# A change to a kernel

A Trainium2 kernel in Tile. Each change is traced through the code before it is run; then its result is given, and at the end why.

## The inputs

From the reference program:

~~~python
D_MODEL = 2048
BATCH = 1
SEQ = 256
DEPTH = 1
GDN_HEADS = 8
GDN_DK = 128
GDN_DV = 128
GDN_CONV = 4
GDN_CHUNK = 64
FOX_HEADS = 8
FOX_DH = 128
FOX_BLOCK = 128
MEM_LEN = 256
MEM_HEADS = 4
MEM_DH = 256
D_FF = 4 * D_MODEL
N_BRANCH = 3
EPS = 1e-6
GDN_QK = GDN_HEADS * GDN_DK
GDN_V = GDN_HEADS * GDN_DV
GDN_QKV = 2 * GDN_QK + GDN_V
FOX_W = FOX_HEADS * FOX_DH
MEM_W = MEM_HEADS * MEM_DH
IN_SPLITS = (GDN_QKV, GDN_V, GDN_HEADS, GDN_HEADS, FOX_W, FOX_W, FOX_W, FOX_HEADS, MEM_W, N_BRANCH * D_MODEL)
D_IN = 2 * GDN_QK + 2 * GDN_V + 2 * GDN_HEADS + 3 * FOX_W + FOX_HEADS + MEM_W + N_BRANCH * D_MODEL
kernel_name = "hybrid_gdn_fox_memory_block"
_drawn_inputs = setup_inputs
def setup_inputs(seed: int = 0) -> dict:
    key = jax.random.key(seed)
    ks = jax.random.split(key, 24)
    L, D = DEPTH, D_MODEL
    nrm = lambda k, shape, fan_in: jax.random.normal(k, shape, jnp.float32) * (fan_in ** -0.5)
    gain = lambda k, shape: 1.0 + 0.02 * jax.random.normal(k, shape, jnp.float32)
    a_log = jnp.log(jax.random.uniform(ks[5], (L, GDN_HEADS), jnp.float32, 1.0, 16.0))
    dt = jnp.exp(jax.random.uniform(ks[6], (L, GDN_HEADS), jnp.float32, np.log(1e-3), np.log(1e-1)))
    dt_bias = dt + jnp.log(-jnp.expm1(-dt))
    return {
        "x": jax.random.normal(ks[0], (BATCH, SEQ, D), jnp.float32),
        "mem": jax.random.normal(ks[1], (BATCH, MEM_LEN, D), jnp.float32),
        "g_mix": gain(ks[2], (L, D)),
        "w_in": nrm(ks[3], (L, D, D_IN), D),
        "conv_w": nrm(ks[4], (L, GDN_CONV, GDN_QKV), GDN_CONV),
        "a_log": a_log,
        "dt_bias": dt_bias,
        "gdn_norm_g": gain(ks[7], (L, GDN_DV)),
        "fox_b_f": jax.random.uniform(ks[8], (L, FOX_HEADS), jnp.float32, 1.0, 4.0),
        "fox_q_norm": gain(ks[9], (L, FOX_DH)),
        "fox_k_norm": gain(ks[10], (L, FOX_DH)),
        "g_mem": gain(ks[11], (L, D)),
        "w_mem_kv": nrm(ks[12], (L, D, 2 * MEM_W), D),
        "mem_q_norm": gain(ks[13], (L, MEM_DH)),
        "mem_k_norm": gain(ks[14], (L, MEM_DH)),
        "w_up_gdn": nrm(ks[15], (L, GDN_V, D), GDN_V),
        "w_up_fox": nrm(ks[16], (L, FOX_W, D), FOX_W),
        "w_up_mem": nrm(ks[17], (L, MEM_W, D), MEM_W),
        "w_out": nrm(ks[18], (L, D, D), D),
        "g_mlp": gain(ks[19], (L, D)),
        "w_ff1": nrm(ks[20], (L, D, D_FF), D),
        "w_ff2": nrm(ks[21], (L, D_FF, D), D_FF),
    }
def setup_inputs(seed=0):
    import zlib
    import numpy as np
    out = dict(_drawn_inputs(seed))
    spreads = {}
    factors = {'g_mix': 4.197,
     'gdn_norm_g': 8.0,
     'fox_q_norm': 8.0,
     'fox_k_norm': 8.0,
     'g_mem': 8.0,
     'mem_q_norm': 8.0,
     'mem_k_norm': 8.0,
     'g_mlp': 3.354}
    for name, (base, spread) in spreads.items():
        noise = np.random.default_rng([zlib.crc32(name.encode()), seed]).standard_normal(out[name].shape)
        drawn = base * np.exp(spread * noise) if base else spread * noise
        out[name] = __import__('jax').numpy.asarray(drawn.astype(out[name].dtype))
    for name, factor in factors.items():
        out[name] = (out[name] * factor).astype(out[name].dtype)
    return out
~~~

## The kernel

This version passes the check below.

~~~python
from contextlib import ExitStack
import numpy as np
import concourse.bass as bass
import concourse.tile as tile
from concourse import mybir
from concourse._compat import with_exitstack
F32 = mybir.dt.float32
F32R = mybir.dt.float32r
AF = mybir.ActivationFunctionType
ALU = mybir.AluOpType
AX = mybir.AxisListType
P = 128
D = 2048
S = 256
KT = D // P
H = 8
DFF = 4 * D
EPS = 1e-6
NEG = -1e30
C_GX, C_GM, C_GL, C_CONV = 0, 16, 32, 48
C_GDN, C_FQ, C_FK, C_MQ, C_MK, C_BIAS, C_ALOG = 144, 145, 146, 147, 149, 151, 152
NPK = 153
K_ID, K_ONE, K_GMASK, K_FMASK, K_M32, K_TBD, K_PBD, K_EV, K_OD, K_RST = (
    0, 128, 256, 640, 1024, 1152, 1156, 1160, 1161, 1162)
NCST = K_RST + 256
N4, N2, NT = 22, 7, 4
NWF, NHI, NLO = 4, 5, 5
XB = 3
PRI = 100
@with_exitstack
def body(ctx: ExitStack, tc: tile.TileContext, I, out, dbg=None):
    nc = tc.nc
    cp = ctx.enter_context(tc.tile_pool(name="cp", bufs=1))
    wp = ctx.enter_context(tc.tile_pool(name="wp", bufs=3))
    s4 = ctx.enter_context(tc.tile_pool(name="s4", bufs=N4))
    s2p = ctx.enter_context(tc.tile_pool(name="s2p", bufs=N2))
    tp = ctx.enter_context(tc.tile_pool(name="tp", bufs=2))
    sp = ctx.enter_context(tc.tile_pool(name="sp", bufs=1))
    pacc = ctx.enter_context(tc.tile_pool(name="pacc", bufs=4, space=bass.MemoryType.PSUM))
    psm = ctx.enter_context(tc.tile_pool(name="psm", bufs=4, space=bass.MemoryType.PSUM))
    dr = ctx.enter_context(tc.tile_pool(name="dr", bufs=1, space=bass.MemoryType.DRAM))
    cnt = [0]
    def nm(s):
        cnt[0] += 1
        return f"{s}{cnt[0]}"
    def t4(name, shape=(P, 4, 256), dt=F32):
        return s4.tile(list(shape), dt, tag="s4", name=nm(name))
    def t2(name, shape=(P, 2, 256), dt=F32):
        return s2p.tile(list(shape), dt, tag="s2", name=nm(name))
    class Blocks:
        def __init__(self, name, n=8, dt=F32):
            self.t = [t4(name, dt=dt) for _ in range(n // 4)]
        def __getitem__(self, k):
            if isinstance(k, slice):
                return self.t[k.start // 4][:, k.start % 4:k.start % 4 + k.stop - k.start, :]
            return self.t[k // 4][:, k % 4, :]
    class Split:
        def __init__(self, name, n=8):
            self.h, self.l = Blocks(name + "h", n, F32R), Blocks(name + "l", n, F32R)
        def __call__(self, k):
            return self.h[k], self.l[k]
    class Pairs:
        def __init__(self, name, n):
            self.t = [t4(name, (P, 2, 2, 256), F32R) for _ in range(n // 2)]
        def __call__(self, k):
            t = self.t[k // 2]
            return t[:, k % 2, 0, :], t[:, k % 2, 1, :]
        def both(self, k):
            return self.t[k // 2][:, k % 2].rearrange("p a t -> p (a t)")
    def sm():
        return psm.tile([P, 512], F32, tag="sm", name=nm("sm"))
    def acc():
        return pacc.tile([P, 512], F32, tag="acc", name=nm("acc"))
    def tap(name, ap):
        if dbg is not None and name in dbg:
            nc.sync.dma_start(dbg[name], ap)
    mm = nc.tensor.matmul
    V, A, G = nc.vector, nc.scalar, nc.gpsimd
    pk = cp.tile([P, NPK], F32, name="pk")
    cst = cp.tile([P, NCST], F32, name="cst")
    nc.sync.dma_start(pk, I["pk"])
    ident = cst[:, K_ID:K_ID + 128]
    ones = cst[:, K_ONE:K_ONE + 128]
    pwt = cp.tile([P, 4], F32, name="pwt")
    for i, e in enumerate((-0.5, 0.5, -1.0)):
        G.memset(pwt[:, i:i + 1], e)
    def power(o, a, e):
        i = {-0.5: 0, 0.5: 1, -1.0: 2}[e]
        q = o.shape[0]
        n = o.shape[1]
        G.tensor_tensor(o, a, pwt[:q, i:i + 1].to_broadcast([q, n]), ALU.pow)
    bg = []
    def spawn(gen):
        bg.append(gen)
        return gen
    def spawn_now(gen):
        next(spawn(gen))
    def tick():
        for g in list(bg):
            if next(g, 0) == 0:
                bg.remove(g)
    def finish(gen):
        while gen in bg:
            if next(gen, 0) == 0:
                bg.remove(gen)
    def wtile(n=2048):
        return wp.tile([P, n], F32, tag="wf", name=nm("wf"), bufs=NWF)
    def split_half(w, i):
        n = w.shape[1] // 2
        c = w[:, i * n:i * n + n]
        hi = wp.tile([P, n], F32R, tag="whi", name=nm("whi"), bufs=NHI)
        lo = wp.tile([P, n], F32R, tag="wlo", name=nm("wlo"), bufs=NLO)
        A.copy(hi, c)
        V.tensor_tensor(lo, c, hi.bitcast(F32), ALU.subtract)
        return hi, lo
    def weights(src, ahead=PRI):
        with tc.high_priority(ahead):
            w = wtile(src.shape[1])
            nc.sync.dma_start(w, src)
            return [split_half(w, i) for i in range(2)]
    def gemm_a(srcs, act, evac, first=None, final=False):
        ps = [acc(), acc()]
        nk = len(srcs) * 4
        for c, src in enumerate(srcs):
            parts = weights(src) if first is None else first[c]
            order = [(k4, tb) for k4 in range(4) for tb in range(2)]
            if final and c == len(srcs) - 1:
                order.sort(key=lambda o: o[1])
            for k4, tb in order:
                k = c * 4 + k4
                xh, xl = act(k)
                wh, wl = (t[:, k4 % 2 * 512:k4 % 2 * 512 + 512] for t in parts[k4 // 2])
                t = slice(tb * 128, tb * 128 + 128)
                mm(ps[tb], xh[:, t], wh, start=(k == 0), stop=False)
                mm(ps[tb], xh[:, t], wl, start=False, stop=False)
                mm(ps[tb], xl[:, t], wh, start=False, stop=(k == nk - 1))
                if final and k == nk - 1:
                    evac(tb, ps[tb])
            tick()
        for tb in range(2):
            if not final:
                with tc.high_priority(PRI + 50):
                    evac(tb, ps[tb])
    def mm3(o, wh, wl, xh, xl, first, last):
        mm(o, wh, xh, start=first, stop=False)
        mm(o, wl, xh, start=False, stop=False)
        mm(o, wh, xl, start=False, stop=last)
    def gemm_b(srcs, act, dst):
        t = t2("lo")
        for f, src in enumerate(srcs):
            ps = acc()
            parts = weights(src)
            for k in range(KT):
                wh, wl = (t_[:, k % 8 * 128:k % 8 * 128 + 128] for t_ in parts[k // 8])
                ops = [(ps, wh, act.both(k)), (ps[:, 0:256], wl, act(k)[0])]
                if k == KT - 1:
                    ops.reverse()
                for i, (o, w, x) in enumerate(ops):
                    mm(o, w, x, start=(k == 0 and i == 0), stop=(k == KT - 1 and i == 1))
            tick()
            A.copy(t[:, f, :], ps[:, 256:512])
            V.tensor_tensor(dst[:, f, :], ps[:, 0:256], t[:, f, :], ALU.add)
    def gemm_b2(srcs, act, dst):
        t = t2("lo")
        ps = [acc(), acc()]
        with tc.high_priority(PRI):
            w = [wtile(src.shape[1]) for src in srcs]
            for w_, src in zip(w, srcs):
                nc.sync.dma_start(w_, src)
            halves = [[split_half(w_, i) for w_ in w] for i in range(2)]
        for k in range(KT):
            ops = []
            for f in range(2):
                wh, wl = (t_[:, k % 8 * 128:k % 8 * 128 + 128] for t_ in halves[k // 8][f])
                ops.append((f, ps[f], wh, act.both(k)))
                ops.append((f, ps[f][:, 0:256], wl, act(k)[0]))
            ops = ops[0::2] + ops[1::2] if k < KT - 1 else ops[1::2] + ops[0::2]
            for i, (f, o, w_, x) in enumerate(ops):
                mm(o, w_, x, start=(k == 0 and i < 2), stop=(k == KT - 1 and i >= 2))
            if k % 8 == 7:
                tick()
        for f in range(2):
            A.copy(t[:, f, :], ps[f][:, 256:512])
            V.tensor_tensor(dst[:, f, :], ps[f][:, 0:256], t[:, f, :], ALU.add)
    def turned(src, n=4):
        a = s2p.tile([P, 4, n, 32], F32, tag="turn", name=nm("ta"), bufs=NT)
        V.transpose(a, src.rearrange("p (c i b) -> p b c i", b=4, i=32))
        d = dr.tile([P, 4, n * 32], F32, tag=f"turn{n}", bufs=4, name=nm("turn"))
        nc.sync.dma_start(d, a.rearrange("p b c r -> p b (c r)"))
        b = s2p.tile([P, 4, n * 32], F32, tag="turn", name=nm("tb"), bufs=NT)
        nc.sync.dma_start(b, d.rearrange("(a q) b x -> (q b) a x", a=4))
        return b.rearrange("p a (c r) -> p c a r", c=n)
    def in_32(ap):
        return ap.rearrange("p c (a r) -> p c a r", a=4)
    def load_T(src, q):
        xt = t4("xt")
        nc.sync.dma_start(xt, src[:, q * 4:q * 4 + 4, :])
        return xt
    def split_scaled(dst, xt, q, gcol, rows=None, ks=range(4)):
        for k in ks:
            g = pk[:, gcol + q * 4 + k:gcol + q * 4 + k + 1]
            h, l = dst(q * 4 + k)
            if rows is None:
                A.activation(h, xt[:, k, :], AF.Copy, scale=g)
                V.scalar_tensor_tensor(l, xt[:, k, :], g, h.bitcast(F32), ALU.mult, ALU.subtract)
            else:
                V.scalar_tensor_tensor(xt[:, k, :], xt[:, k, :], g, rows, ALU.mult, ALU.mult)
                A.copy(h, xt[:, k, :])
                V.tensor_tensor(l, xt[:, k, :], h.bitcast(F32), ALU.subtract)
    def row_stats(name, src):
        ss = sp.tile([P, 2, 2], F32, name=nm(name))
        for tb in range(2):
            for i in range(2):
                xt = t4("xs", (P, 1024))
                nc.sync.dma_start(xt, src[tb][:, i * 1024:i * 1024 + 1024])
                A.activation(xt, xt, AF.Square, accum_out=ss[:, tb, i:i + 1])
            yield 1
        st = sp.tile([P, 2], F32, name=nm(name))
        V.tensor_reduce(st, ss, AX.X, ALU.add)
        V.tensor_scalar(st, st, 1.0 / D, EPS, ALU.mult, ALU.add)
        power(rstd[name], st, -0.5)
        yield 1
    rstd = {n: sp.tile([P, 2], F32, name="rstd_" + n) for n in ("m", "x")}
    rstd_m, rstd_x = rstd["m"], rstd["x"]
    rbc = cp.tile([P, 256], F32, name="rbc")
    mact, hact = Split("m", 16), Pairs("h", 16)
    xt0, w0 = t4("xt"), wtile()
    first = [[]]
    for i in range(2):
        nc.sync.dma_start(xt0[:, 2 * i:2 * i + 2, :], I["memT"][:, 2 * i:2 * i + 2, :])
        nc.sync.dma_start(w0[:, i * 1024:i * 1024 + 1024], I["w_kv"][0, 0][:, i * 1024:i * 1024 + 1024])
    for i in range(2):
        split_scaled(mact, xt0, 0, C_GM, ks=(2 * i, 2 * i + 1))
        first[0].append(split_half(w0, i))
    for q in range(1, 4):
        split_scaled(mact, load_T(I["memT"], q), q, C_GM)
        first.append(weights(I["w_kv"][0, q], 0))
    def prep_x():
        nc.sync.dma_start(cst, I["cst"])
        yield 1
        for _ in row_stats("m", I["mem"]):
            yield 1
        for _ in row_stats("x", I["x"]):
            yield 1
        pr = sm()
        for tb in range(2):
            dg = tp.tile([P, 128], F32, tag="dg", name=nm("dg"), bufs=1)
            V.tensor_scalar(dg, ident, rstd_x[:, tb:tb + 1], None, ALU.mult)
            mm(pr[:, tb * 128:tb * 128 + 128], ones, dg, start=True, stop=True)
        A.copy(rbc, pr[:, :256])
        yield 1
        for q in range(4):
            xt = load_T(I["xT"], q)
            for i in range(2):
                split_scaled(hact, xt, q, C_GX, rbc, ks=(2 * i, 2 * i + 1))
                yield 1
    gq = cp.tile([P, 3], F32, name="gq")
    V.tensor_scalar(gq[:, 0:1], pk[:, C_FQ:C_FQ + 1], 128 ** -0.5, None, ALU.mult)
    V.tensor_scalar(gq[:, 1:3], pk[:, C_MQ:C_MQ + 2], 256 ** -0.5, None, ALU.mult)
    def head_scale(ps, rs, nh, dh, f2):
        sc = {} if rs is None else {"scale": rs}
        f = tp.tile([P, 4], F32, tag="hnf", name=nm("hnf"), bufs=4)
        sq = t2("sq", (P, 512))
        if nh == 2:
            for h in range(2):
                A.activation(sq[:, h * dh:h * dh + dh], ps[:, h * dh:h * dh + dh], AF.Square, **sc,
                             accum_out=f[:, h:h + 1])
        else:
            A.activation(sq, ps, AF.Square, **sc)
            V.tensor_reduce(f[:, :nh], sq.rearrange("p (h d) -> p h d", h=nh), AX.X, ALU.add)
        V.tensor_scalar(f[:, :nh], f[:, :nh], 1.0 / dh, EPS, ALU.mult, ALU.add)
        power(f2, f[:, :nh], -0.5)
        if rs is not None:
            V.tensor_scalar(f2, f2, rs, None, ALU.mult)
    def heads_T(n, dst, tb, gains):
        pt = turned(n)
        yield 1
        yield 1
        ng = len(gains)
        for gi, g in enumerate(gains):
            A.activation(in_32(dst[:, gi:4:ng, tb * 128:tb * 128 + 128]), pt[:, gi:4:ng], AF.Copy, scale=g)
    def key_T(ps, rs, nh, dh, dst, tb, gains):
        f2 = tp.tile([P, 4], F32, tag="hnf2", name=nm("hnf2"), bufs=4)[:, :nh]
        head_scale(ps, rs, nh, dh, f2)
        n = t2("hn", (P, 512))
        V.tensor_tensor(n.rearrange("p (h d) -> p h d", h=nh), ps.rearrange("p (h d) -> p h d", h=nh),
                        f2.unsqueeze(2).to_broadcast([P, nh, dh]), ALU.mult)
        yield 1
        yield from heads_T(n, dst, tb, gains)
    def query_T(ps, rs, nh, dh, dst, tb, gains, f2):
        head_scale(ps, rs, nh, dh, f2)
        yield from heads_T(ps, dst, tb, gains)
    def split(o_h, o_l, ps):
        A.copy(o_h, ps)
        V.tensor_tensor(o_l, ps, o_h.bitcast(F32), ALU.subtract)
    kTm = [t4("kTm") for _ in range(2)]
    vm = [t4("vm", (P, 2, 512)) for _ in range(2)]
    bg_prep = spawn(prep_x())
    for g in range(2):
        def ev(tb, ps, g=g):
            spawn_now(key_T(ps, rstd_m[:, tb:tb + 1], 2, 256, kTm[g], tb,
                            [pk[:, C_MK + i:C_MK + i + 1] for i in range(2)]))
        gemm_a([I["w_kv"][g, c] for c in range(4)], mact, ev, first if g == 0 else None)
    for g in range(2):
        def ev(tb, ps, g=g):
            A.activation(vm[g][:, tb, :], ps, AF.Copy, scale=rstd_m[:, tb:tb + 1])
        gemm_a([I["w_kv"][2 + g, c] for c in range(4)], mact, ev)
    finish(bg_prep)
    qTm = [t4("qTm") for _ in range(2)]
    fqm = sp.tile([P, 2, 4], F32, name="fqm")
    oM = Split("oM")
    def mem_attn(h):
        pl = sm()
        for tb in range(2):
            for d in range(2):
                c = h % 2 * 2 + d
                mm(pl[:, tb * 256:tb * 256 + 256], qTm[h // 2][:, c, tb * 128:tb * 128 + 128],
                   kTm[h // 2][:, c, :], start=(d == 0), stop=(d == 1))
        L = t2("Lm", (P, 2, 2, 128))
        small = lambda n: tp.tile([P, 2], F32, tag=n, name=nm(n))
        mx, sv, rs = small("mmx"), small("msv"), small("mrs")
        V.tensor_reduce(mx, pl.rearrange("p (b k) -> p b k", b=2), AX.X, ALU.max, negate=True)
        V.tensor_tensor(mx, mx, fqm[:, :, h], ALU.mult)
        for tb in range(2):
            c = slice(tb * 256, tb * 256 + 256)
            A.activation(L[:, :, tb, :], pl[:, c].rearrange("p (b k) -> p b k", b=2), AF.Exp,
                         bias=mx[:, tb:tb + 1], scale=fqm[:, tb, h:h + 1], accum_out=sv[:, tb:tb + 1])
        V.reciprocal(rs, sv)
        for tb in range(2):
            V.tensor_scalar(L[:, :, tb, :], L[:, :, tb, :], rs[:, tb:tb + 1], None, ALU.mult)
        yield 1
        pt = turned(L.rearrange("p b c k -> p (b c k)"))
        yield 1
        yield 1
        pT = t2("pTm", (P, 512))
        A.copy(in_32(pT.rearrange("p (c t) -> p c t", c=4)), pt)
        yield 1
        po = sm()
        for d in range(2):
            for kb in range(2):
                w = h % 2 * 256 + d * 128
                mm(po[:, d * 256:d * 256 + 256], vm[h // 2][:, kb, w:w + 128],
                   pT[:, kb * 256:kb * 256 + 256], start=(kb == 0), stop=(kb == 1))
        split(oM.h[2 * h:2 * h + 2], oM.l[2 * h:2 * h + 2], po.rearrange("p (a t) -> p a t", a=2))
    def mem_heads():
        for h in range(4):
            for _ in mem_attn(h):
                yield 1
            yield 1
    NR = 96
    E = []
    colb = sp.tile([P, 2, 8], F32, name="colb")
    colc = sp.tile([P, 2, 8], F32, name="colc")
    colt = sp.tile([P, 8, 6], F32, name="colt")
    d_row = dr.tile([16, 256], F32, name="d_row")
    def head_scalars():
        pssm = sm()
        wsm = weights(I["w_small"])
        for k in range(KT):
            wh, wl = (t[:, k % 8 * NR:k % 8 * NR + NR] for t in wsm[k // 8])
            mm3(pssm[:NR, :256], wh, wl, *hact(k), k == 0, k == KT - 1)
        rows = [t4("rows", (NR, 4, 256)) for _ in range(2)]
        t_, e_, u_, w_ = (rows[0][:, i, :] for i in range(4))
        r_, mn, bc = (rows[1][:, i, :] for i in range(3))
        beta, cum = bc[0:32], bc
        V.memset(bc[32:64], 0.0)
        V.tensor_scalar(t_, pssm[:NR, :256], pk[:NR, C_BIAS:C_BIAS + 1], None, ALU.add)
        A.activation(e_, t_, AF.Abs)
        A.activation(e_, e_, AF.Exp, scale=-1.0)
        V.tensor_scalar(u_, e_, 1.0, None, ALU.add)
        V.reciprocal(r_, u_)
        V.scalar_tensor_tensor(w_, u_, -1.0, e_, ALU.add, ALU.subtract)
        V.tensor_tensor(w_, w_, r_, ALU.mult)
        A.activation(e_, u_, AF.Ln)
        V.tensor_tensor(w_, e_, w_, ALU.subtract)
        V.tensor_scalar(mn, t_, 0.0, None, ALU.min)
        A.activation(beta, mn[0:32, :], AF.Exp)
        V.tensor_tensor(beta, beta, r_[0:32, :], ALU.mult)
        V.tensor_tensor(mn[64:96, :], mn[64:96, :], w_[64:96, :], ALU.subtract)
        V.tensor_tensor_scan(cum[64:96, :], ones[64:96, 0:1].to_broadcast([32, 256]), mn[64:96, :], 0.0,
                             ALU.mult, ALU.add)
        ea = sp.tile([64, 1], F32, name="ea")
        A.activation(ea[32:64, :], pk[32:64, C_ALOG:C_ALOG + 1], AF.Exp)
        V.tensor_scalar(t_[32:64, :], t_[32:64, :], 0.0, None, ALU.max)
        V.tensor_tensor(w_[32:64, :], w_[32:64, :], t_[32:64, :], ALU.add)
        V.tensor_scalar(w_[32:64, :], w_[32:64, :], ea[32:64, :], -1.0, ALU.mult, ALU.mult)
        gam = t2("gam", (64, 4, 64))
        gam_f = gam.rearrange("p c t -> p (c t)")
        V.tensor_tensor_scan(gam_f[32:64, :], cst[32:64, K_RST:K_RST + 256], w_[32:64, :], 0.0, ALU.mult, ALU.add)
        yield 1
        g_ = gam[32:64]
        gt = sp.tile([64, 4, 1], F32, name="gt")
        V.tensor_copy(gt[32:64], gam[32:64, :, 63:64])
        ct = t4("ct", (64, 4, 4, 64))
        V.memset(ct[32:64], 0.0)
        for c in range(4):
            V.tensor_scalar(ct[32:64, c, c, :], g_[:, c, :], -1.0, None, ALU.mult)
            if c < 3:
                V.tensor_scalar(ct[32:64, c + 1, c, :], g_[:, c, :], -1.0, gt[32:64, c, :], ALU.mult, ALU.add)
        for d in (2, 3):
            for c in range(4 - d):
                V.tensor_scalar(ct[32:64, c + d, c, :], ct[32:64, c + d - 1, c, :], gt[32:64, c + d - 1, :], None,
                                ALU.add)
        ct_f = ct.rearrange("p a c t -> p a (c t)")
        nc.sync.dma_start(d_row[0:8, :], gam_f[32:40, :])
        nc.sync.dma_start(d_row[8:16, :], cum[64:72, :])
        yield 1
        pcol, pct = sm(), sm()
        for tb in range(2):
            nc.tensor.transpose(pcol[:, tb * NR:tb * NR + NR], bc[:, tb * 128:tb * 128 + 128], ident[0:NR, 0:NR])
        for i, (tb, c) in enumerate(((0, 0), (0, 1), (0, 2), (0, 3), (1, 2), (1, 3))):
            nc.tensor.transpose(pct[:, i * 8:i * 8 + 8], ct_f[32:40, c, tb * 128:tb * 128 + 128],
                                ident[32:40, 32:40])
        pc2 = pcol[:, 0:2 * NR].rearrange("p (b r) -> p b r", b=2)
        V.tensor_copy(colb, pc2[:, :, 0:8])
        V.tensor_copy(colc, pc2[:, :, 64:72])
        V.tensor_copy(colt.rearrange("p h s -> p s h"), pct[:, 0:48].rearrange("p (s h) -> p s h", s=6))
    def decay(hf):
        mk = cst[:, K_GMASK:K_GMASK + 384]
        gb = t4("gb")
        nc.sync.dma_start(gb, d_row[hf * 4:hf * 4 + 4, :].partition_broadcast(P))
        e = (t4("Ea", (P, 4, 4, 64)), t2("Eb", (P, 4, 2, 64)))
        yield 1
        for b, (s0, s1) in enumerate(((0, 4), (4, 6))):
            n = (s1 - s0) * 64
            V.tensor_tensor(e[b].rearrange("p h s t -> p h (s t)"), gb[:, :, 256 - n:256],
                            mk[:, s0 * 64:s1 * 64].unsqueeze(1).to_broadcast([P, 4, n]), ALU.add)
            V.tensor_tensor(e[b], e[b], colt[:, hf * 4:hf * 4 + 4, s0:s1].unsqueeze(3).to_broadcast(
                [P, 4, s1 - s0, 64]), ALU.add)
            yield 1
        for b in range(2):
            A.activation(e[b], e[b], AF.Exp)
        E.append([t.rearrange("p h s t -> p h (s t)") for t in e])
    oA = []
    o_tok = [None, None]
    zt = []
    def conv_pair(xp, ft0, dst, then):
        y = t2("cy")
        for f in range(2):
            cw = lambda i: pk[:, C_CONV + (ft0 + f) * 4 + i:C_CONV + (ft0 + f) * 4 + i + 1]
            A.activation(y[:, f, :], xp[:, f, 1:257], AF.Copy, scale=cw(0))
            for i in range(1, 4):
                V.scalar_tensor_tensor(y[:, f, :], xp[:, f, 1 + i:257 + i], cw(i), y[:, f, :], ALU.mult, ALU.add)
        yield 1
        A.activation(dst, y, AF.Silu)
        for _ in then():
            yield 1
    def gdn_gemm(hf):
        kT, qT = t4("kT"), t4("qT")
        vt = t4("vt", (P, 2, 4, 128))
        sums = tp.tile([P, 2, 2, 4], F32, tag="sums", name=nm("sums"))
        nk = tp.tile([P, 2, 4], F32, tag="nk", name=nm("nk"))
        sc = tp.tile([P, 2, 4], F32, tag="sc", name=nm("sc"))
        rq = tp.tile([P, 2, 4], F32, tag="rq", name=nm("rq"))
        flat = lambda t: t.rearrange("p b h -> p (b h)")
        st = dict(kT=kT, qT=qT, vt=vt, rq=rq, sc=sc)
        def squares(w, pr_):
            def then():
                d = (kT, qT)[w][:, pr_ * 2:pr_ * 2 + 2, :]
                sq = t2("ksq")
                A.activation(sq, d, AF.Square)
                yield 1
                pss = sm()
                for f in range(2):
                    for tb in range(2):
                        mm(pss[:, tb * 2 + f:tb * 2 + f + 1], sq[:, f, tb * 128:tb * 128 + 128], ones[:, 0:1],
                           start=True, stop=True)
                V.tensor_scalar(sums[:, w, :, pr_ * 2:pr_ * 2 + 2],
                                pss[:, 0:4].rearrange("p (b f) -> p b f", b=2), EPS, None, ALU.add)
                if pr_ == 1 and w == 0:
                    power(flat(nk), flat(sums[:, 0]), 0.5)
                    power(flat(sc), flat(sums[:, 0]), -1.0)
                    V.tensor_tensor(sc, sc, colb[:, :, hf * 4:hf * 4 + 4], ALU.mult)
                if pr_ == 1 and w == 1:
                    power(flat(rq), flat(sums[:, 1]), -0.5)
                    V.tensor_scalar(rq, rq, 128 ** -0.5, None, ALU.mult)
            return then
        def values(vT, pr_):
            def then():
                pv = turned(vT.rearrange("p f t -> p (f t)"))
                yield 1
                yield 1
                for f in range(2):
                    for tb in range(2):
                        h = pr_ * 2 + f
                        V.tensor_scalar(vt[:, tb, h, :].rearrange("p (a r) -> p a r", a=4), pv[:, f * 2 + tb],
                                        nk[:, tb, h:h + 1], None, ALU.mult)
            return then
        last = None
        for w, base in ((0, 8), (1, 0), (2, 16)):
            for pr_ in range(2):
                ft0 = base + hf * 4 + pr_ * 2
                xp = tp.tile([P, 2, 260], F32, tag="xp", name=nm("xp"), bufs=2)
                V.memset(xp[:, :, 0:4], 0.0)
                gemm_b([I["w_qkv"][ft0], I["w_qkv"][ft0 + 1]], hact, xp[:, :, 4:260])
                if w < 2:
                    dst, then = (kT, qT)[w][:, pr_ * 2:pr_ * 2 + 2, :], squares(w, pr_)
                else:
                    vT = t2("vT")
                    dst, then = vT, values(vT, pr_)
                last = spawn(conv_pair(xp, ft0, dst, then))
        return st, last
    NB, NU = 8, 32
    def gdn_chain(hf, st):
        kT, qT, vt, rq, sc = (st[n] for n in ("kT", "qT", "vt", "rq", "sc"))
        Eh = E[hf]
        Mt = (t4("Mta"), t2("Mtb", (P, 4, 128)))
        At = (t4("Ata"), t2("Atb", (P, 4, 128)))
        def products(dst, rhs, heads):
            for h in heads:
                p = sm()
                mm(p[:, 0:256], kT[:, h, 0:128], rhs[:, h, :], start=True, stop=True)
                mm(p[:, 256:384], kT[:, h, 128:256], rhs[:, h, 128:256], start=True, stop=True)
                for tb, (a0, a1) in enumerate(((0, 256), (256, 384))):
                    V.scalar_tensor_tensor(dst[tb][:, h, :], p[:, a0:a1], sc[:, tb, h:h + 1], Eh[tb][:, h, :],
                                           ALU.mult, ALU.mult)
        for hs in ((0, 1), (2, 3)):
            products(Mt, kT, hs)
            yield 1
        dM = dr.tile([2, 4, P, 32], F32, tag="dM", bufs=2, name=nm("dM"))
        for b in range(4):
            q = slice(b * 32, b * 32 + 32)
            for tb in range(2):
                nc.sync.dma_start(dM[tb, :, q, :].rearrange("h j i -> j h i"), Mt[tb][q, :, q])
        Mu = t4("Mu", (NU, 32, 32))
        nc.sync.dma_start(Mu, dM.rearrange("t h (b j) i -> (t h b) j i", b=4))
        X = t4("X", (NU, 32, 32))
        G.memset(X, 0.0)
        G.memset(X.rearrange("p a b -> p (a b)")[:, 0:1024:33], 1.0)
        for hs in ((0, 1), (2, 3)):
            products(At, qT, hs)
            yield 1
        for j in range(31):
            n = 31 - j
            t = tp.tile([NU, 256], F32, tag="Xt", name=nm("Xt"), bufs=1)[:, 0:n * (j + 1)].rearrange(
                "p (i c) -> p i c", i=n)
            V.tensor_tensor(t, Mu[:, j, j + 1:32].unsqueeze(2).to_broadcast([NU, n, j + 1]),
                            X[:, j:j + 1, 0:j + 1].to_broadcast([NU, n, j + 1]), ALU.mult)
            V.tensor_tensor(X[:, j + 1:32, 0:j + 1], X[:, j + 1:32, 0:j + 1], t, ALU.subtract)
            if j % XB == XB - 1:
                yield 1
        dX = dr.tile([NU, 1024], F32, tag="dX", bufs=2, name=nm("dX"))
        nc.sync.dma_start(dX, X.rearrange("p i c -> p (i c)"))
        Tc, TTc = (t2(n, (P, NB, 32)) for n in ("Tc", "TTc"))
        nc.sync.dma_start(Tc, dX.rearrange("(u b) (i c) -> (b i) u c", b=4, c=32))
        Ms = t4("Ms", (P, 2, 4, 128))
        for tb in range(2):
            G.tensor_tensor(Ms[:, tb], Mt[tb][:, :, 0:128],
                            cst[:, K_M32:K_M32 + 128].unsqueeze(1).to_broadcast([P, 4, 128]), ALU.mult)
        yield 1
        V.transpose(TTc.rearrange("p u c -> p (u c)"), Tc.rearrange("p u c -> p (u c)"))
        TTbd = t4("TTbd", (P, NB, 4, 32))
        V.tensor_tensor(TTbd, TTc.unsqueeze(2).to_broadcast([P, NB, 4, 32]),
                        cst[:, K_TBD:K_TBD + 4].unsqueeze(1).unsqueeze(3).to_broadcast([P, NB, 4, 32]), ALU.mult)
        yield 1
        p1 = sm()
        for u in range(NB):
            mm(p1[:, u * 32:u * 32 + 32], Ms[:, u // 4, u % 4, :], Tc[:, u, :], start=True, stop=True)
        Pc = t2("Pc", (P, NB, 32))
        A.copy(Pc, p1[:, 0:256].rearrange("p (u c) -> p u c", u=NB))
        Pbd = t4("Pbd", (P, NB, 4, 32))
        V.tensor_tensor(Pbd, Pc.unsqueeze(2).to_broadcast([P, NB, 4, 32]),
                        cst[:, K_PBD:K_PBD + 4].unsqueeze(1).unsqueeze(3).to_broadcast([P, NB, 4, 32]), ALU.mult)
        yield 1
        p2 = sm()
        for u in range(NB):
            mm(p2[:, u * 32:u * 32 + 32], Pbd[:, u].rearrange("p a c -> p (a c)"), TTc[:, u, :], start=True, stop=True)
        TT = t4("TT", (P, NB, 4, 32))
        p2v = p2[:, 0:256].rearrange("p (u c) -> p u c", u=NB)
        for hv in range(2):
            q = slice(hv * 64, hv * 64 + 64)
            G.memset(TT[q, :, 2 - 2 * hv:4 - 2 * hv, :], 0.0)
            V.tensor_scalar(TT[q, :, 2 * hv, :], TTc[q], cst[q, K_EV:K_EV + 1], None, ALU.mult)
            V.scalar_tensor_tensor(TT[q, :, 2 * hv + 1, :], TTc[q], cst[q, K_OD:K_OD + 1], p2v[q],
                                   ALU.mult, ALU.subtract)
        TTf = TT.rearrange("p u a c -> p u (a c)")
        yield 1
        hc = lambda h: slice(h * 128, h * 128 + 128)
        v4 = lambda p: p.rearrange("p (h d) -> p h d", h=4)
        us = []
        for tb in range(2):
            vb = vt[:, tb]
            if tb == 1:
                pm = sm()
                for h in range(4):
                    mm(pm[:, hc(h)], Mt[0][:, h, 128:256], us[0][:, h, :], start=True, stop=True)
                V.tensor_tensor(vb, vb, v4(pm), ALU.subtract)
                yield 1
            pa = sm()
            for h in range(4):
                mm(pa[0:64, hc(h)], TTf[0:64, tb * 4 + h, 0:64], vb[0:64, h, :], start=True, stop=True)
            ua = t2("ua", (P, 4, 128))
            A.copy(ua[0:64], v4(pa)[0:64])
            yield 1
            pb = sm()
            for h in range(4):
                mm(pb[:, hc(h)], Mt[tb][0:64, h, 0:128], ua[0:64, h, :], start=True, stop=True)
            V.tensor_tensor(vb[64:128], vb[64:128], v4(pb)[64:128], ALU.subtract)
            yield 1
            pu = sm()
            for h in range(4):
                mm(pu[:, hc(h)], TTf[:, tb * 4 + h, :], vb[:, h, :], start=True, stop=True)
            u = t2("u", (P, 4, 128))
            A.copy(u, v4(pu))
            us.append(u)
            yield 1
        u0, u1 = us
        o = t4("o_tok", (P, 2, 4, 128))
        oss = tp.tile([P, 2, 4], F32, tag="oss", name=nm("oss"))
        junk = tp.tile([P, 128], F32, tag="oj", name=nm("oj"), bufs=1)
        p9s = []
        for tb in range(2):
            p9 = sm()
            for h in range(4):
                mm(p9[:, hc(h)], At[0][:, h, tb * 128:tb * 128 + 128], u0[:, h, :], start=True, stop=(tb == 0))
                if tb == 1:
                    mm(p9[:, hc(h)], At[1][:, h, :], u1[:, h, :], start=False, stop=True)
            p9s.append(p9)
            for h in range(4):
                A.activation(junk, p9[:, hc(h)], AF.Square, scale=rq[:, tb, h:h + 1], accum_out=oss[:, tb, h:h + 1])
        V.tensor_scalar(oss, oss, 1.0 / 128, EPS, ALU.mult, ALU.add)
        fr = tp.tile([P, 2, 4], F32, tag="fr", name=nm("fr"))
        power(fr.rearrange("p b h -> p (b h)"), oss.rearrange("p b h -> p (b h)"), -0.5)
        V.tensor_tensor(fr, fr, rq, ALU.mult)
        yield 1
        for tb in range(2):
            V.tensor_tensor(o[:, tb], v4(p9s[tb]), fr[:, tb, :].unsqueeze(2).to_broadcast([P, 4, 128]), ALU.mult)
        while len(zt) <= hf:
            yield 1
        V.tensor_tensor(o, o, zt[hf].rearrange("p b (h d) -> p b h d", h=4), ALU.mult)
        yield 1
        while len(oA) <= hf:
            oA.append(Split("oA", 4))
        pts = [turned(o[:, tb].rearrange("p h d -> p (h d)")) for tb in range(2)]
        yield 1
        yield 1
        for tb in range(2):
            t = slice(tb * 128, tb * 128 + 128)
            oh, ol = (in_32(x.t[0][:, :, t]) for x in (oA[hf].h, oA[hf].l))
            gcol = pk[:, C_GDN:C_GDN + 1]
            A.activation(oh, pts[tb], AF.Copy, scale=gcol)
            for c in range(4):
                V.scalar_tensor_tensor(ol[:, c], pts[tb][:, c], gcol, oh[:, c].bitcast(F32), ALU.mult, ALU.subtract)
            yield 1
    oB = []
    FS = ((0, 128), (128, 384))
    def fox_gemm(g):
        qT, kT, v = t4("qTf"), t4("kTf"), t4("vf", (P, 2, 512))
        fq = tp.tile([P, 2, 4], F32, tag="fqf", name=nm("fqf"))
        def ev_q(tb, ps):
            spawn_now(query_T(ps, None, 4, 128, qT, tb, [gq[:, 0:1]], fq[:, tb, :]))
        def ev_k(tb, ps):
            spawn_now(key_T(ps, None, 4, 128, kT, tb, [pk[:, C_FK:C_FK + 1]]))
        def ev_v(tb, ps):
            A.copy(v[:, tb, :], ps)
        for i, ev in enumerate((ev_q, ev_k, ev_v)):
            gemm_a([I["w_fox"][2 * i + g, c] for c in range(4)], hact, ev)
        return qT, kT, v, fq
    def fox_attn(g, qT, kT, v, fq):
        oB.append(Split("oB", 4))
        cum_bc = t4("cum_bc")
        nc.sync.dma_start(cum_bc, d_row[8 + g * 4:12 + g * 4, :].partition_broadcast(P))
        fmask = cst[:, K_FMASK:K_FMASK + 384]
        yield 1
        for hp_ in range(2):
            L = tp.tile([P, 2, 384], F32, tag="Lf", name=nm("Lf"), bufs=2)
            for f in range(2):
                h = hp_ * 2 + f
                pl = sm()
                mm(pl[:, 0:128], qT[:, h, 0:128], kT[:, h, 0:128], start=True, stop=True)
                mm(pl[:, 128:384], qT[:, h, 128:256], kT[:, h, :], start=True, stop=True)
                for tb, (a0, a1) in enumerate(FS):
                    c = g * 4 + h
                    V.scalar_tensor_tensor(L[:, f, a0:a1], fmask[:, a0:a1], colc[:, tb, c:c + 1],
                                           cum_bc[:, h, 0:a1 - a0], ALU.add, ALU.subtract)
                    V.scalar_tensor_tensor(L[:, f, a0:a1], pl[:, a0:a1], fq[:, tb, h:h + 1], L[:, f, a0:a1],
                                           ALU.mult, ALU.add)
            yield 1
            small = lambda n: tp.tile([P, 2, 2], F32, tag=n, name=nm(n))
            mx, sv, rs = small("fmx"), small("fsv"), small("frs")
            for b, (a0, a1) in enumerate(FS):
                V.tensor_reduce(mx[:, :, b:b + 1], L[:, :, a0:a1], AX.X, ALU.max, negate=True)
            for f in range(2):
                for b, (a0, a1) in enumerate(FS):
                    A.activation(L[:, f, a0:a1], L[:, f, a0:a1], AF.Exp, bias=mx[:, f, b:b + 1],
                                 accum_out=sv[:, f, b:b + 1])
            V.reciprocal(rs, sv)
            for f in range(2):
                for b, (a0, a1) in enumerate(FS):
                    V.tensor_scalar(L[:, f, a0:a1], L[:, f, a0:a1], rs[:, f, b:b + 1], None, ALU.mult)
            yield 1
            pts = [turned(L[:, f, :], 3) for f in range(2)]
            yield 1
            yield 1
            pTs = []
            for f in range(2):
                pT = t2("pTf", (P, 384))
                A.copy(in_32(pT.rearrange("p (c t) -> p c t", c=3)), pts[f])
                pTs.append(pT)
            yield 1
            po = sm()
            for f in range(2):
                h = hp_ * 2 + f
                mm(po[:, f * 256:f * 256 + 256], v[:, 0, h * 128:h * 128 + 128], pTs[f][:, 0:256],
                   start=True, stop=False)
                mm(po[:, f * 256 + 128:f * 256 + 256], v[:, 1, h * 128:h * 128 + 128], pTs[f][:, 256:384],
                   start=False, stop=True)
            hs = slice(hp_ * 2, hp_ * 2 + 2)
            split(oB[g].h[hs], oB[g].l[hs], po.rearrange("p (a t) -> p a t", a=2))
            yield 1
    y, yT = [], []
    def tok_tiles(name):
        t = [[t4(name, (P, 1024)) for _ in range(2)] for _ in range(2)]
        return lambda tb, g: t[tb][g // 2][:, g % 2 * 512:g % 2 * 512 + 512]
    def gate(br, g, dst):
        def ev(tb, ps):
            A.activation(dst(tb), ps, AF.Sigmoid)
        gemm_a([I["w_gate"][br * 4 + g, c] for c in range(4)], hact, ev)
    def y_T(tb, g):
        pt = turned(y[0](tb, g))
        yield 1
        yield 1
        t = slice(tb * 128, tb * 128 + 128)
        split(in_32(yT[0].h.t[g][:, :, t]), in_32(yT[0].l.t[g][:, :, t]), pt)
        yield 1
    def up(br, g, act, gt, last=False):
        def ev(tb, ps):
            ys = y[0](tb, g)
            if gt is None:
                V.tensor_tensor(ys, ps, ys, ALU.mult)
                return
            V.tensor_tensor(gt[tb], ps, gt[tb], ALU.mult)
            V.tensor_tensor(ys, ys, gt[tb], ALU.add)
            if last:
                spawn_now(y_T(tb, g))
        gemm_a([I["w_up"][br, g, c] for c in range(2)], act, ev)
    def combine(br, act, last):
        for g in range(4):
            gt = [tp.tile([P, 512], F32, tag="gt", name=nm("gt"), bufs=2) for _ in range(2)]
            gate(br, g, lambda tb: gt[tb])
            up(br, g, act, gt, last)
    for g in range(2):
        def ev(tb, ps, g=g):
            spawn_now(query_T(ps, None, 2, 256, qTm[g], tb, [gq[:, 1 + i:2 + i] for i in range(2)],
                              fqm[:, tb, 2 * g:2 * g + 2]))
        gemm_a([I["w_mq"][g, c] for c in range(4)], hact, ev)
    hs_gen = spawn(head_scalars())
    next(hs_gen)
    spawn(mem_heads())
    def decays():
        while hs_gen in bg:
            yield 1
        for hf in range(2):
            for _ in decay(hf):
                yield 1
    dec = spawn(decays())
    st0, last0 = gdn_gemm(0)
    def chain_after(hf, st, last):
        while last in bg or len(E) <= hf:
            yield 1
        for _ in gdn_chain(hf, st):
            yield 1
    c0 = spawn(chain_after(0, st0, last0))
    st1, last1 = gdn_gemm(1)
    c1 = spawn(chain_after(1, st1, last1))
    for g in range(2):
        ztile = t4("zt", (P, 2, 512))
        def ev(tb, ps, ztile=ztile):
            A.activation(ztile[:, tb, :], ps, AF.Silu)
        gemm_a([I["w_z"][g, c] for c in range(4)], hact, ev)
        zt.append(ztile)
    f0 = fox_gemm(0)
    a0 = spawn(fox_attn(0, *f0))
    y.append(tok_tiles("y"))
    for g in range(4):
        gate(0, g, lambda tb: y[0](tb, g))
    finish(c0)
    finish(c1)
    for g in range(4):
        up(0, g, lambda k: oA[k // 4](k % 4), None)
    f1 = fox_gemm(1)
    a1 = spawn(fox_attn(1, *f1))
    combine(2, oM, False)
    finish(a0)
    finish(a1)
    yT.append(Split("y", 16))
    combine(1, lambda k: oB[k // 4](k % 4), True)
    xcol = tok_tiles("x2")
    for tb in range(2):
        for i in range(4):
            nc.sync.dma_start(xcol(tb, i), I["x"][tb][:, i * 512:i * 512 + 512])
    s2 = sp.tile([P, 2, 4], F32, name="s2")
    h2 = Pairs("h2", 16)
    def x2_T(tb, g):
        xs = xcol(tb, g)
        if g < 3:
            pt = turned(xs)
            yield 1
            yield 1
            pts = [pt[:, c] for c in range(4)]
            wide = lambda ap: ap.rearrange("p (a r) -> p a r", a=4)
        else:
            pt = sm()
            for c in range(4):
                nc.tensor.transpose(pt[:, c * 128:c * 128 + 128], xs[:, c * 128:c * 128 + 128], ident)
            pts = [pt[:, c * 128:c * 128 + 128] for c in range(4)]
            wide = lambda ap: ap
        for c in range(4):
            k = g * 4 + c
            t = slice(tb * 128, tb * 128 + 128)
            gc = pk[:, C_GL + k:C_GL + k + 1]
            o_h, o_l = (wide(b_[:, t]) for b_ in h2(k))
            A.activation(o_h, pts[c], AF.Copy, scale=gc)
            V.scalar_tensor_tensor(o_l, pts[c], gc, o_h.bitcast(F32), ALU.mult, ALU.subtract)
        junk = t2("sq", (P, 512))
        A.activation(junk, xs, AF.Square, accum_out=s2[:, tb, g:g + 1])
        yield 1
    for g in range(4):
        def ev(tb, ps, g=g):
            xs = xcol(tb, g)
            V.tensor_tensor(xs, xs, ps, ALU.add)
            (spawn_now if g < 3 else spawn)(x2_T(tb, g))
        gemm_a([I["w_out"][g, c] for c in range(4)], yT[0], ev)
    tick()
    s2s = sp.tile([P, 2], F32, name="s2s")
    V.tensor_reduce(s2s, s2, AX.X, ALU.add)
    V.tensor_scalar(s2s, s2s, 1.0 / D, EPS, ALU.mult, ALU.add)
    r2 = sp.tile([P, 2], F32, name="r2")
    V.reciprocal(r2, s2s)
    for q in range(4):
        u = Split("u", 16)
        for fp in range(8):
            r = t2("fr")
            gemm_b2([I["w_ff1"][q * 16 + fp * 2 + i] for i in range(2)], h2, r)
            A.activation(r, r, AF.Relu)
            V.tensor_tensor(r, r, r, ALU.mult)
            sl = slice(fp * 2, fp * 2 + 2)
            split(u.h[sl], u.l[sl], r)
        for g in range(4):
            def ev(tb, ps, g=g):
                xs = xcol(tb, g)
                n = 256 if q == 3 and g == 3 else 512
                for i in range(0, 512, n):
                    V.scalar_tensor_tensor(xs[:, i:i + n], ps[:, i:i + n], r2[:, tb:tb + 1], xs[:, i:i + n],
                                           ALU.mult, ALU.add)
                    if q == 3:
                        nc.sync.dma_start(out[tb * 128:tb * 128 + 128, g * 512 + i:g * 512 + i + n], xs[:, i:i + n])
            gemm_a([I["w_ff2"][g, q * 4 + c] for c in range(4)], u, ev, final=(q == 3 and g == 3))
def constants():
    c = np.zeros((P, NCST), np.float32)
    p = np.arange(P)
    c[:, K_ID:K_ID + 128] = np.eye(P)
    c[:, K_ONE:K_ONE + 128] = 1.0
    i = np.arange(256)
    c[:, K_GMASK:K_GMASK + 256] = np.where(p[:, None] > i[None, :], NEG, 0.0)
    c[:, K_GMASK + 256:K_GMASK + 384] = np.where(p[:, None] > i[None, :128], NEG, 0.0)
    c[:, K_FMASK:K_FMASK + 128] = np.where(i[None, :128] > p[:, None], NEG, 0.0)
    c[:, K_FMASK + 128:K_FMASK + 384] = np.where(i[None, :] > p[:, None] + 128, NEG, 0.0)
    jb, ib = p[:, None] // 32, np.arange(128)[None, :] // 32
    c[:, K_M32:K_M32 + 128] = (jb % 2 == 0) & (ib == jb + 1)
    b4 = np.arange(4)[None, :]
    c[:, K_TBD:K_TBD + 4] = b4 == jb
    c[:, K_PBD:K_PBD + 4] = (jb % 2 == 1) & (b4 == jb - 1)
    c[:, K_EV] = p // 32 % 2 == 0
    c[:, K_OD] = p // 32 % 2 == 1
    c[:, K_RST:K_RST + 256] = i[None, :] % 64 != 0
    return c
def prep(inp):
    f = {k: np.asarray(v) for k, v in inp.items()}
    w = f["w_in"][0]
    def blk_a(w):
        K, N = w.shape
        return np.ascontiguousarray(
            w.reshape(K // 512, 4, 128, N // 512, 512).transpose(3, 0, 2, 1, 4)).reshape(N // 512, K // 512, P, 2048)
    def blk_b(w):
        K, N = w.shape
        return np.ascontiguousarray(
            w.reshape(K // 128, 128, N // 128, 128).transpose(2, 1, 0, 3)).reshape(N // 128, P, K)
    def xT(x):
        return np.ascontiguousarray(x.reshape(256, 16, 128).transpose(2, 1, 0))
    x, mem = f["x"][0], f["mem"][0]
    sm = np.zeros((D, 96), np.float32)
    sm[:, 0:8] = w[:, 4096:4104]
    sm[:, 32:40] = w[:, 4104:4112]
    sm[:, 64:72] = w[:, 7184:7192]
    pk = np.zeros((P, NPK), np.float32)
    col = lambda v: v.reshape(-1, P).T
    pk[:, C_GX:C_GX + 16] = col(f["g_mix"][0])
    pk[:, C_GM:C_GM + 16] = col(f["g_mem"][0])
    pk[:, C_GL:C_GL + 16] = col(f["g_mlp"][0])
    pk[:, C_CONV:C_CONV + 96] = f["conv_w"][0].reshape(4, 24, P).transpose(2, 1, 0).reshape(P, 96)
    pk[:, C_GDN:C_GDN + 1] = col(f["gdn_norm_g"][0])
    pk[:, C_FQ:C_FQ + 1] = col(f["fox_q_norm"][0])
    pk[:, C_FK:C_FK + 1] = col(f["fox_k_norm"][0])
    pk[:, C_MQ:C_MQ + 2] = col(f["mem_q_norm"][0])
    pk[:, C_MK:C_MK + 2] = col(f["mem_k_norm"][0])
    pk[32:40, C_BIAS] = f["dt_bias"][0]
    pk[64:72, C_BIAS] = f["fox_b_f"][0]
    pk[32:40, C_ALOG] = f["a_log"][0]
    return {
        "x": np.ascontiguousarray(x.reshape(2, P, D)),
        "mem": np.ascontiguousarray(mem.reshape(2, P, D)),
        "xT": xT(x), "memT": xT(mem),
        "pk": pk, "cst": constants(),
        "w_small": np.ascontiguousarray(sm.reshape(16, P, 96).transpose(1, 0, 2)).reshape(P, 16 * 96),
        "w_qkv": blk_b(w[:, 0:3072]),
        "w_z": blk_a(w[:, 3072:4096]),
        "w_fox": blk_a(w[:, 4112:7184]),
        "w_mq": blk_a(w[:, 7192:8216]),
        "w_gate": blk_a(w[:, 8216:14360]),
        "w_kv": blk_a(f["w_mem_kv"][0]),
        "w_up": np.stack([blk_a(f[n][0]) for n in ("w_up_gdn", "w_up_fox", "w_up_mem")]),
        "w_out": blk_a(f["w_out"][0]),
        "w_ff1": blk_b(f["w_ff1"][0]),
        "w_ff2": blk_a(f["w_ff2"][0]),
    }
def kernel(**inputs):
    import concourse.bacc as bacc
    from concourse.bass_utils import run_bass_kernel_spmd
    arrays = prep(inputs)
    nc = bacc.Bacc("TRN2", target_bir_lowering=False, num_devices=1)
    aps = {k: nc.dram_tensor(k, v.shape, F32, kind="ExternalInput").ap() for k, v in arrays.items()}
    out = nc.dram_tensor("out", (S, D), F32, kind="ExternalOutput").ap()
    with tile.TileContext(nc) as tc:
        body(tc, aps, out)
    r = run_bass_kernel_spmd(nc, [arrays], core_ids=[0])
    return r.results[0]["out"].reshape(1, S, D)
~~~

## The check

Each version is built for the chip and then run in the instruction-level simulator with its race detector on. The run must end, and the outputs must be finite and agree with the reference within bounds. A version can fail by a data race, a semaphore race, a deadlock, NaN or inf, wrong values, a read of memory that it has not written, or a refusal by the build. The simulator fills memory that was never written with NaN and refuses most reads of bytes that still belong to an earlier tile. Tile gives a tile its slot at its first write; tiles of one tag take their slots in the order in which the code first writes them, while other ready work may be reordered; a deadlock over slots is found when the kernel is built.

## Change 1, to the kernel above

~~~diff
--- before.py
+++ after.py
@@ -23,7 +23,7 @@
 K_ID, K_ONE, K_GMASK, K_FMASK, K_M32, K_TBD, K_PBD, K_EV, K_OD, K_RST = (
     0, 128, 256, 640, 1024, 1152, 1156, 1160, 1161, 1162)
 NCST = K_RST + 256
-N4, N2, NT = 22, 7, 4
+N4, N2, NT = 23, 6, 3
 NWF, NHI, NLO = 4, 5, 5
 XB = 3
 PRI = 100
~~~

### Trace

1. The diff has one hunk: `N4, N2, NT = 22, 7, 4` becomes `23, 6, 3`. It sets `bufs` for tag "s4" (pool `s4`), tag "s2" and tag "turn" (both in `s2p`). No shape, index, PSUM bank or instruction changes.

2. Space. An s4 tile is (4,256) fp32, 4096 B per partition. An s2 tile is 2048 B. A "turn" tile is at most 4·4·32·4 = 2048 B. The change is +4096 − 2048 − 2048 = 0 B, so the SBUF total is that of the version that passes.

3. Ordering of reused slots. Tile tracks read, write and release dependencies of each tile, so fewer slots give more waits, not unordered accesses. The remaining question is whether a first write can wait on a slot whose release needs that same write. Tiles live in code order are counted by `tick()`, T1 being the first in `gdn_gemm(0)`.

4. s2, first trips. T4: `pTm`, `Eb0`, `lo`, `ksq` make 4. T8: `lo`, `Eb0`, `Eb1`, `ksq` make 4. T14, last tick of `gdn_gemm(0)`: `Eb0`, `Eb1`, `lo`, `pTm`, `cy`, and `vT` written by `A.activation(dst, y, AF.Silu)`: 6 of 6, which fits.

5. s2, middle trips in `gdn_gemm(1)`, with chain 0 started at T16. T18: `lo`, `Eb0`, `Eb1`, `Mtb`, `cy`, then `Atb`: 6; `ksq` then replaces `cy`. T19: `Eb0`, `Eb1`, `Mtb`, `Atb`, `ksq`, `pTm`: 6, after which the second `products(At, ...)` frees `Eb0`. T26: `Eb1`, `Mtb`, `Atb`, `lo`, `cy`, `vT`: 6. All fit.

6. s2 with both chains. T31: `Eb1`, `Mtb0`, `Atb0`, `Tc`, `Mtb1`, `TTc`: 6. T32: the `p1` matmuls end `Tc`, then `Pc` makes 6; after `Pbd` is formed `Pc` goes and `Atb1` makes 6. T36 adds `u0` to `Mtb0`, `Atb0`, `Mtb1`, `Atb1`: 5. T38 adds `ua` of tb=1: 6.

7. Directly after T38, `ev_q` of `fox_gemm(0)` calls `query_T`, whose `sq = t2("sq", (P, 512))` would be the seventh live tile. Does this deadlock? `ua` is released by `mm(pb[:, hc(h)], Mt[tb][0:64, h, 0:128], ua[0:64, h, :], ...)`, in code at T39. That matmul reads `Mt` and `ua`, both written already, and needs one "sm" bank. `pa` gave its bank back after `A.copy(ua[0:64], ...)`, and `query_T` takes no "sm". `pb` itself needs no s2 slot. Ready work may pass the waiting ACTIVATE, so `pb` runs, `ua` is released and `sq` gets its slot. This costs a delay and forms no cycle.

8. "turn", alone. In `turned`, `a` is finished by the DMA into `d` before `b` is written, so one call holds one slot at a time. Early code keeps at most two `b` tiles (two `query_T`, or `mem_attn` plus `values` at T12). This is within 3.

9. "turn" at T43. Chain 0 makes `pts` (two `b` tiles) and the two `key_T` generators each call `turned`: four live with three slots. The last `V.transpose` waits. The holders are released at T45–T46 by `A.activation(oh, pts[tb], ...)` with its subtracts, and by the `heads_T` activation into `kTf`. None reads a later "turn" tile. They need s4 slots for `Ms`, `oA` (two), `TTbd` and `kTf`, and also for chain 1's `Pbd` and `vf`, first written before `oA`. The live s4 set there is `hact` 8, `oM` 4, `vt`, `Mta`, `Ata`, `zt1`, `qTf`: 17; the `p1` matmuls end `Ms` and nothing reads `TTbd`, so the other five make 22 of 23. `X` and `Mu` of chain 1 end with the solve and `dX`, and `o_tok` is read before the waiting transpose. The holders drain.

10. "turn" at T57. `fox_attn(0)` holds two `b` tiles and chain 1 asks for two: the fourth waits. Fox's tiles end in `A.copy(in_32(pT...), pts[f])`, which needs two s2 slots. By then `u0`, `u1`, `Atb1`, `Mtb1` have had their last reads (T51–T53), so s2 is free. The s2/turn cross wait does not close.

11. Remaining places. `y_T` and `x2_T` hold two "turn" tiles for two ticks, and four ticks or more separate groups. `gemm_b2` holds `lo` and `fr`: 2. `fox_attn(1)` runs with no chain and holds two of each tag.

12. Weighing. Values and sizes are unchanged, and code-order demand exceeds the new counts at T38, T43 and T57. The riskiest is `sq` after T38, closed by the independent `pb` matmul that frees `ua`. A residual risk is a scheduling order not foreseen by the count. The forecast is that the build finds an order and the check passes.

Verdict before the run: it passes the check (chance of passing: 86 in 100).

### Result

The version passed the check.

## Why change 1 passed

A near version deadlocked:

~~~text
DeadlockException: Deadlock detected!
Tile Atb582_3131 (needed by I-3263, InstTensorScalarPtr from kernel.py::515) is waiting for a slot of tag 's2' of pool 's2p' (bufs=5); all of that tag's slots are held by Atb435_2354, Eb302_1633, Mtb433_2352, Mtb580_3129, Tc605_3239.
Tile sm626_3350 (needed by I-3351, InstMatmult from kernel.py::558) is waiting for a slot of tag 'sm' of pool 'psm' (bufs=4); all of that tag's slots are held by sm611_3259, sm612_3264, sm619_3306, sm620_3311.
Tile acc687_3612 (needed by I-3624, InstMatmult from kernel.py::134) is waiting for a slot of tag 'acc' of pool 'pacc' (bufs=4); all of that tag's slots are held by acc586_3145, acc587_3146, acc636_3378, acc637_3379.
[cut]
~~~

From that version to this one:

~~~diff
--- before.py
+++ after.py
@@ -24,5 +24,5 @@
     0, 128, 256, 640, 1024, 1152, 1156, 1160, 1161, 1162)
 NCST = K_RST + 256
-N4, N2, NT = 23, 5, 4
+N4, N2, NT = 23, 6, 3
 NWF, NHI, NLO = 4, 5, 5
 XB = 3
~~~

Every pool limit still has a way to drain. The tightest point is tag "s2" when the two GDN chains overlap.

Counting `tick()` from the first in `gdn_gemm(0)`, chain 0 writes `Tc` at T30. In that same tick chain 1 first writes `Atb` through `products(At, qT, hs)`. Chain 0 writes `TTc` only at T31.

The near version had five slots there, all held by chain 0's `Mtb433`, `Atb435` and `Tc605`, and by chain 1's `Mtb580` and `Eb302`. `Atb582` waited. `Eb302` is released only after `products(At, qT, ...)` for all four heads, which write `Atb582`. `Tc605` needs `V.transpose(TTc...)`, whose first write follows in the tag's order. The "sm" and "acc" waits in the message likely follow from this.

`N4, N2, NT = 23, 6, 3` gives `Atb582` the sixth slot. `TTc` is then a seventh demand, but `products` for heads (2, 3) needs no new s2 slot. It finishes, releases chain 1's `Eb`, and `TTc` proceeds. The rule comes from the stated Tile behaviour: a slot is taken at first write, in code order within a tag. The message shows the wait and its holders, and the code closes the cycle. Dropping NT to 3 pays for the space, and its waits also drained in this build.

On a chip. No chip run of this version is shown, and a pass in the simulator leaves that open.

The trace in hindsight. The forecast was right. Step 3's rule decided it, but the tightest s2 point was missed.

Step 4, "T14, last tick of `gdn_gemm(0)`": six `gemm_b` calls of two ticks end at T12.

Step 5, "T26: ... `lo`": `gdn_gemm(1)` ends at T24 and its last `lo` is then read.

Step 6, "T31: `Eb1`, `Mtb0`, `Atb0`, `Tc`, `Mtb1`, `TTc`: 6": `Atb1` is first written at T30, so the demand is 7; it is not first written at T32.

Step 7, "Directly after T38": `ev_q` follows T36, when `Mtb0`, `Atb0`, `Mtb1`, `Atb1` and `u0` are live, so `sq` is sixth. Step 12 repeats T38 and omits T31. It also omits the point after T40, where `Atb0`, `u0`, `u1`, `Mtb1`, `Atb1` and the first `hn` make the second `sq` of `key_T` a seventh demand.

Step 9, "T43": `ev_k` follows T40, so the `key_T` generators call `turned` at T41 and read its result at T43. Four are still wanted at T43, but the transpose that waits is chain 0's own for tb=1, so "`o_tok` is read before the waiting transpose" is false. The `heads_T` activations at T43 free the slot.

Step 10, "T57": chain 1 runs twelve ticks behind chain 0, so its `pts` come at T55, between fox's `turned` at T54 and its `pT` at T56. Step 12 repeats T57.

The pass settles the doubt over an unforeseen build order.

To carry over. When a shared tag's `bufs` is traded between pools, list the first writes of interleaved generators tick by tick, and check that each full point has a holder whose release needs no later first write of that tag.
